# A change to a kernel

A Trainium2 kernel in raw Bass. Each change is traced through the code before it is run; then its result is given, and at the end why.

## The inputs

From the reference program:

~~~python
D_MODEL = 1024
BATCH = 1
SEQ = 256
DEPTH = 2
CHUNK = 64
Q_BLOCK = 128
EPS = 1e-6
MAX_OFFSET = 4096
HG_HEADS = 4
HG_DK = 128
HG_DV = 128
HG_WIDTH = HG_HEADS * HG_DV
MLA_HEADS = 8
MLA_NOPE = 64
MLA_ROPE = 32
MLA_V = 64
MLA_Q_LORA = 384
MLA_KV_LORA = 256
MLA_DQK = MLA_NOPE + MLA_ROPE
MLA_WIDTH = MLA_HEADS * MLA_V
ROPE_BASE = 10000.0
N_EXPERTS = 16
N_GROUPS = 4
EXPERTS_PER_GROUP = N_EXPERTS // N_GROUPS
TOPK_GROUPS = 1
TOP_K = 2
D_EXPERT = 512
IN_SIZES = (HG_HEADS * HG_DK,
            HG_HEADS * HG_DK,
            HG_HEADS * HG_DV,
            HG_WIDTH,
            MLA_Q_LORA,
            MLA_KV_LORA,
            MLA_ROPE,
            2 * D_MODEL)
IN_COLS = int(sum(IN_SIZES))
IN_SPLITS = tuple(int(v) for v in np.cumsum(IN_SIZES)[:-1])
LEFT_CHUNKS = 8
BAND_CHUNKS = LEFT_CHUNKS + 1
N_HEADS = 16
HEAD_DIM = D_MODEL // N_HEADS
REL_CLIP = 128
LRU_WIDTH = ((4 * D_MODEL // 3 + 127) // 128) * 128
N_LRU_BLOCKS = 16
LRU_C = 8.0
def setup_inputs(seed=0):
    out = dict(first_inputs(seed))
    for name, value in second_inputs(seed + 1).items():
        if name != "x":
            out[name + "_2"] = value
    return out
def setup_inputs(seed=0):
    import zlib
    import numpy as np
    out = dict(_drawn_inputs(seed))
    spreads = {}
    factors = {'norm1_g': 4.376,
     'hg_lb_logits': 4.016,
     'hg_norm_g': 3.82,
     'q_norm_g': 4.455,
     'kv_norm_g': 5.911,
     'final_g': 2.854,
     'lru_gate_a_b_2': 8.0,
     'lru_gate_x_b_2': 8.0,
     'kv_norm_g_2': 6.421,
     'kv_ada_b_2': 8.0,
     'k_norm_g_2': 8.0,
     'q_norm_g_2': 8.0,
     'rel_bias_2': 3.052}
    for name, (base, spread) in spreads.items():
        noise = np.random.default_rng([zlib.crc32(name.encode()), seed]).standard_normal(out[name].shape)
        drawn = base * np.exp(spread * noise) if base else spread * noise
        out[name] = __import__('jax').numpy.asarray(drawn.astype(out[name].dtype))
    for name, factor in factors.items():
        out[name] = (out[name] * factor).astype(out[name].dtype)
    return out
~~~

## The kernel

This version passes the check below. Parts that the changes do not touch are left out, as marked.

~~~python
from contextlib import ExitStack
import numpy as np
import concourse.bass as bass
from concourse import mybir
ALU = mybir.AluOpType
ACT = mybir.ActivationFunctionType
AX = mybir.AxisListType.X
F32 = mybir.dt.float32
F32R = mybir.dt.float32r
I32 = mybir.dt.int32
P = 128
D = 1024
T = 256
KT = D // P
TT = T // P
EPS = 1e-6
HH, DK = 4, 128
# ... lines 18 to 20 left out
NE, NG, DE = 16, 4, 512
# ... lines 22 to 28 left out
SLOTS, SLOT = 6, 4096
MIX_SLOTS = SLOTS - 1
PARTS, PART = 4, 1024
MODS = 6 * KT
AU = MODS * P // 512
EARLY = 4
LATE = AU - EARLY
# ... lines 36 to 49 left out
    at = 0
# ... lines 51 to 57 left out
NCOLS = _cols()
N1G, HGN, QNG, KVNG, N2G, LP = 0, 8, 12, 15, 17, 25
CONST = {}
def _const():
    at = 0
# ... lines 63 to 67 left out
NCONST = _const()
# ... lines 69 to 76 left out
RING = [0, 1, "ada0", "ada1", 2, "ada2", 3, "ada3", 4, "ada4", 5, "ada5", 6, "ada6", 7, "ada7", 8, "ada8", 9, 10, 11,
        "ada9", "ada10", "ada11", 12, 13, 14, 15]
AT = {u: i for i, u in enumerate(RING)}
# ... lines 80 to 83 left out
STATIC_IN = [len(range(s, len(RING), MIX_SLOTS)) for s in range(MIX_SLOTS)] + [0]
PER_LAYER = STATIC_IN
# ... lines 86 to 94 left out
        self.sem, self.names, self.n, self.given = sem, names, len(names), 0
    def one(self, name):
        assert self.names[self.given % self.n] == name, (self.names[self.given % self.n], name)
        self.given += 1
        return 1
    def at(self, name, turn=0):
        return turn * self.n + self.names.index(name) + 1
class Turns(Steps):
    def __init__(self, sem, names, first):
        super().__init__(sem, names)
        self.first = first
    def one(self, name):
        assert self.names[self.given % self.n] == name, (self.names[self.given % self.n], name)
        self.given += 1
        return 1
    def at(self, name, turn=0):
        return turn * self.n + (self.first + self.names.index(name) + 1)
FILL = ["hgate0", "hgate1", "cq0", "cq1", "ckv", "kr", "gates0", "gates1", "gates2",
        "gates3", "gates4", "gates5", "gates6", "gates7"]
W_PARTS = [(f"f{i // 2}", 0, P * i, P) for i in range(4)] + [(f"q{i // 2}", 1, P * i, P) for i in range(4)]
# ... lines 115 to 124 left out
def row(j):
# ... lines 126 to 182 left out
def transposed_act(nc, act, bank, PE, AC, l, tag, g, pT):
    act.wait_ge(PE.sem, PE.at(f"{tag}pT{g}", l))
    nc.scalar.activation(pT[:, 512 * g:512 * g + 512], bank(f"{tag}pT{g}")[:, :], ACT.Copy)\
        .then_inc(AC.sem, AC.one(f"{tag}pT{g}"))
def outputs_act(nc, act, bank, PE, AC, l, tag, o):
    for g in range(4):
        act.wait_ge(PE.sem, PE.at(f"{tag}ov{g}", l))
        for j in range(2):
            ins = nc.scalar.activation(o[VD * j:VD * j + VD, g, :],
                                       bank(f"{tag}ov{g}")[0:VD, T * j:T * j + T], ACT.Copy)
# ... lines 193 to 216 left out
def four(name):
    return [f"{name}{g}" for g in range(4)]
# ... lines 219 to 225 stand in the diff
    emptied("f0", "f1", "q0", "q1", "v0", "v1")
    fill = list(FILL)
# ... lines 228 to 234 left out
    s += six("e") + six("pT") + four("ov") + SQ2 + ["norm2", "router"] + four("rows") + SQ0 + ["next norm"]
    return s
# ... lines 237 to 243 stand in the diff
    for job in FILL[8:]:
        s += low(job)
# ... lines 246 to 263 left out
for n in range(NB):
    if n + 2 < NB and BLOCKS[n + 2][1] and pair_of(n + 2) not in PAIRS:
        PAIR_BEHIND[n] = pair_of(n + 2)
    elif n + 1 < NB and not BLOCKS[n][1] and BLOCKS[n][0] % 2 and BLOCKS[n][0] + 1 < NE:
# ... lines 268 to 296 left out
def last_mod_unit(j):
    if j < LATE + AU:
        return ("ada", 2 + (j >= LATE), KT, 0, 512 * (j + EARLY - AU * (j >= LATE)), 512)
# ... lines 300 to 341 left out
def program(nc, xT, positions, cols, consts, ext, w):
    pe1, act1, dve1 = pe_jobs(), act_steps(), dve_steps()
    with ExitStack() as ctx:
        sem = lambda name: ctx.enter_context(nc.semaphore(name))
# ... lines 346 to 348 left out
        ring = ctx.enter_context(nc.sbuf_tensor("ring", [P, SLOTS * SLOT], F32))
# ... lines 350 to 364 left out
        par = sb("par", NCOLS)
        con = sb("con", NCONST)
        posi = sb("posi", T, dt=I32)
        trig = sb("trig", 2 * T)
        lp = sb("lp", LP)
# ... lines 370 to 372 left out
        lbs = sb("lbs", 4 * HH)
        cact = sb("cact", 2 * KT)
# ... lines 375 to 381 left out
        zeros = ctx.enter_context(nc.sbuf_tensor("zeros", [P, 512], mybir.dt.bfloat16))
        lbl = sb("lbl", 2 * HH)
        wr_sb = sb("w_router", KT * NE)
# ... lines 385 to 390 left out
        ring_lo = nc.alloc_sbuf_tensor_at("ring_lo", [P, SLOTS * SLOT], F32R, offset=ring_at)
# ... lines 392 to 422 left out
        hgate = view(mix, 11264 + 16 * T, HH, T)
# ... lines 424 to 439 left out
        cond_now = view(hidden_sb, 0, KT, LATE + 31)
        cond_next = view(hidden_sb, KT * (LATE + 31), KT, EARLY + 31)
# ... lines 442 to 452 left out
        def w_hi(n):
            at = (SLOTS - 1) * SLOT + PART * (n % PARTS)
            return ring_lo[:, at:at + PART].rearrange("p (k c) -> p k c", k=KT)[:, :, 0:W_PARTS[n][3]]
        def w_unit(n, t):
            _, u, c0, width = W_PARTS[n]
            at = AT[u] % MIX_SLOTS * SLOT
            return t[:, at:at + KT * UNITS[u][3]].rearrange("p (k c) -> p k c", k=KT)[:, :, c0:c0 + width]
        def part_hi(j):
            return view(split_w, 2 * PART * (j % PARTS), KT, P)
        def part_lo(j):
            return view(split_w, 2 * PART * (j % PARTS) + PART, KT, P)
        def expert_weights(n):
            b = n % BUFFERS
            return xw if b == 2 else ring[:, 3 * SLOT * b:3 * SLOT * (b + 1)]
# ... lines 467 to 471 left out
        wr = view(wr_sb, 0, KT, NE)
        rbias = sb("router_bias", NE)[:, :]
# ... lines 474 to 476 left out
        sm = small[:, 96:640]
        nmax = [small[:, 96:120], small[:, 256:280]]
# ... lines 479 to 484 stand in the diff
        expert_full = [[sem(f"expert_{n}_{b}_full") for n in ("gate", "up", "down")] for b in range(BUFFERS)]
        cleared = sem("token_rows_cleared")
# ... lines 487 to 490 left out
        P0 = Steps(sem("prologue_pe"), ["row0", "row1", "norm", "row2", "row3", "columns"])
        A0 = Steps(sem("prologue_act"), ["c", "sq", "trig", "lb", "rows"])
        V0 = Steps(sem("prologue_dve"), ["zeros", "condition", "angles", "lb", "mods"])
        first_rows = mix[:, 4096:4608]
        rows_now = rs.rearrange("p a b -> p (a b)")
# ... lines 496 to 501 stand in the diff
        turning = [job for job in pe1 if job[1]]
        bank_of = {n: banks[i % 7] for i, (n, _) in enumerate(turning)}
        before = {n: turning[i - 7] for i, (n, _) in enumerate(turning) if i >= 7}
# ... lines 505 to 514 left out
        p2_, pT2 = [view(mix, 8192, 3072), ring[:, 3 * SLOT:3 * SLOT + 3072]], view(mix, 11264, 3072)
# ... lines 516 to 520 left out
        PR, AR, VR = Steps(sem("lru_pe_done"), [n for n, _ in R_JOBS]), Steps(sem("lru_act_done"), R_ACT), Steps(sem("lru_dve_done"), R_DVE)
        PA, AA, VA = Steps(sem("attn_pe_done"), [n for n, _ in A_JOBS]), Steps(sem("attn_act_done"), A_ACT), Steps(sem("attn_dve_done"), A_DVE)
        MLP = [(Turns(sem(f"mlp{i}_pe_done"), p, 2 * len(p)), Turns(sem(f"mlp{i}_act_done"), a, 2 * len(a)),
                Turns(sem(f"mlp{i}_dve_done"), v, 2 * len(v))) for i, (p, a, v) in enumerate(MLP_STEPS)]
# ... lines 525 to 528 left out
        y_rows = nc.dram_tensor("expert_out_rows", (CAP * (NE + XB), D), F32, kind="Internal").ap()
        R_BASE = [(i < EARLY) + 2 * PER_LAYER[i] for i in range(SLOTS)]
# ... lines 531 to 539 left out
        a_bank, a_old = banks_of(A_JOBS, 8)
        def heads(ap, n):
            return ap.unsqueeze(1).broadcast_to([ap.shape[0], n, ap.shape[1]])
# ... lines 543 to 554 stand in the diff
            def flat_slot(u, n):
# ... lines 556 to 563 stand in the diff
                        if u < EARLY:
                            sp.wait_ge(P0.sem, P0.at(f"row{u}"))
# ... lines 566 to 571 left out
                    else:
                        sp.wait_ge(PE.sem, PE.at(LAST_USE[u - MIX_SLOTS], l))
# ... lines 574 to 576 left out
                    s = u % MIX_SLOTS
                    sp.dma_start(flat_slot(s, width), unit_rows(w[name][at], height * c0, width)).then_inc(ring_full[s], 16)
                matrices = ("w_gate", "w_up", "w_down")
                def load(n, parts, which=None):
                    i, is_extra = BLOCKS[n]
                    for j in parts:
                        to = expert_weights(n)[:, SLOT * j:SLOT * j + SLOT]
                        m = w[matrices[j]][l:l + 1, bass.ds(which[0], 1) if is_extra else slice(i, i + 1)]
# ... lines 585 to 601 left out
                for n in range(BUFFERS, NB):
                    i, is_extra = BLOCKS[n]
                    which = None
                    if is_extra:
                        if i == 0:
                            sp.wait_ge(DV.sem, DV.at("rows of tokens", l))
                        e = sp.value_load(extra[0:1, i:i + 1], min_val=0, max_val=NE - 1)
# ... lines 609 to 615 left out
            for u, unit in enumerate(R_UNITS):
# ... lines 617 to 625 left out
                if len(unit) == 1:
                    sp.dma_start(slot(u, len(BAND), P), w[unit[0]].rearrange("p (n e) -> p n e", e=P))\
                        .then_inc(ring_full[s], 16)
                else:
# ... lines 630 to 632 left out
                    sp.dma_start(flat_slot(u, nk * n), unit_rows(src, at, nk * n)).then_inc(ring_full[s], 16)
            def mlp_units(layer, j, pair, waits):
                s1, s2 = MLP_SLOTS[layer][2 * pair:2 * pair + 2]
                waits(0)
                sp.dma_start(flat_slot(s1, SLOT), w["mlp_w1_2"][layer, bass.ds(j, 1)].rearrange("a p n -> p (a n)"))\
                    .then_inc(ring_full[s1], 16)
                waits(1)
                sp.dma_start(flat_slot(s2, SLOT), w["mlp_w2_2"][layer, bass.ds(j, 1)].rearrange("a p n -> p (a n)"))\
                    .then_inc(ring_full[s2], 16)
# ... lines 642 to 652 left out
            for u, unit in enumerate(A_UNITS):
# ... lines 654 to 660 left out
                if len(unit) == 1:
# ... lines 662 to 664 left out
                    src = bass.AP(rows.tensor, off, [[511, P], [P * 512, NH2], [1, n]])
                    sp.dma_start(slot(s, NH2, n), src).then_inc(ring_full[s], 16)
                else:
                    name, _, nk, _, c0, n = unit
                    sp.dma_start(flat_slot(s, nk * n), unit_rows(w[name][0], D * c0, nk * n)).then_inc(ring_full[s], 16)
# ... lines 670 to 685 left out
        def split_products(pe, out, hi, lo, x_hi, x_lo, start=False, stop=False, **kw):
            pe.matmul(out, hi, x_hi, start=start, stop=False, **kw)
            pe.matmul(out, hi, x_lo, start=False, stop=False, **kw)
            return pe.matmul(out, lo, x_hi, start=False, stop=stop, **kw)
# ... lines 690 to 703 left out
        def _(pe):
            pe.wait_ge(V0.sem, V0.at("zeros"))
            def full(u, l):
                s = AT[u] % MIX_SLOTS
                turn = AT[u] // MIX_SLOTS
                pe.wait_ge(ring_full[s], l * (16 * PER_LAYER[s]) + 16 * ((s < EARLY) + turn + 1))
            def tiles(bank, place, w_ap, c0, nk, rhs, width=P, halfway=None):
                for k in range(nk):
                    if halfway and k == nk // 2:
                        halfway()
# ... lines 714 to 720 stand in the diff
                    ins = pe.matmul(banks[7][g:g + 32, :], cond[:, k, at - j:at - j + 32], unit[:, k, :],
                                    start=(j == 0 and k < 4), stop=(j == n - 1 and k >= 4), skip_group_check=True)
# ... lines 723 to 726 left out
                return ins
            pe.wait_ge(V0.sem, V0.at("condition"))
# ... lines 729 to 734 stand in the diff
                pe.wait_ge(ring_full[u % SLOTS], 16 * (u // SLOTS + 1))
                condition_row(u, slot(u, KT, 512), EARLY, cond_now, LATE - 1).then_inc(P0.sem, P0.one(f"row{u}"))
            pe.wait_ge(A0.sem, A0.at("rows"))
            to_columns(banks[5], first_rows).then_inc(P0.sem, P0.one("columns"))
            for l in range(2):
                def job(name):
                    if name in before:
                        old, by = before[name]
                        who = AC if by == "act" else DV
                        pe.wait_ge(who.sem, who.at(old, l))
# ... lines 745 to 750 left out
                def pair_tiles(name, u, j0, rhs, nk, n=2, halfway=None):
                    b = job(name)
                    for i in range(n):
                        ins = tiles(b, i, slot(AT[u] % MIX_SLOTS, nk, UNITS[u][3]), P * (j0 + i), nk, rhs,
                                    halfway=halfway if i == 0 else None)
                    ins.then_inc(PE.sem, PE.one(name))
                def ada_row(j):
                    full(f"ada{j}", l)
                    cond, at = (cond_now, LATE - 1) if j < LATE else (cond_next, AU - 1)
# ... lines 760 to 770 stand in the diff
                        if k % 4 == 0:
                            pe.wait_ge(DV.sem, DV.at(f"h lo{k // 4}", l))
                        ins = pe.matmul(bank[:, 0:T], hi[:, k, :], hx_lo[:, k, :], start=False, stop=(k == KT - 1))
                    return ins
                def split_tiles(name):
                    b = job(name)
                    for i, n in enumerate(parts_of(name)):
# ... lines 778 to 784 stand in the diff
                                                 hx_hi[:, k, :], hx_lo[:, k, :], start=(k == 0), stop=(k == KT - 1))
                    ins.then_inc(PE.sem, PE.one(name))
                for name in ("f0", "f1", "q0", "q1"):
# ... lines 788 to 790 left out
                for n in parts_of("v1"):
                    pe.wait_ge(DV.sem, DV.at(f"lo{n}", l))
                v_hi = ring_lo[:, (SLOTS - 1) * SLOT:].rearrange("p (j k c) -> p k j c", j=PARTS, k=KT)
                at = AT[2] % MIX_SLOTS * SLOT
                v_lo = ring_lo[:, at:at + SLOT].rearrange("p (k j c) -> p k j c", k=KT, j=PARTS)
                for t in range(TT):
                    b = job(f"v{t}")
                    out = b[:, :].rearrange("p (j c) -> p j c", j=PARTS)
# ... lines 799 to 810 left out
                for i, name in enumerate(MASKED):
                    if i == 0:
                        pe.wait_ge(DV.sem, DV.at("fk", l))
                        pe.wait_ge(AC.sem, AC.at("q1", l))
# ... lines 815 to 817 left out
                    for t in range(TT):
                        b = job(f"{name} t{t}")
                        for h in range(HH):
# ... lines 821 to 826 left out
                for h in range(HH):
# ... lines 828 to 1026 left out
            def unit(u, base):
                s = A_SLOT[u] if base is A_BASE else u % SLOTS
                pe.wait_ge(ring_full[s], 16 * (base[s] + u // SLOTS + 1))
            def r_job(name):
                if name in r_old:
                    old, by = r_old[name]
                    who = AR if by == "act" else VR
                    pe.wait_ge(who.sem, who.at(old))
                return r_bank[name]
            def sum_squares(b, sq, n, A=None, names=None):
                for k in range(n):
                    if names and k % 2 == 0:
                        pe.wait_ge(A.sem, A.at(names[k // 2]))
# ... lines 1040 to 1042 left out
            pe.wait_ge(VR.sem, VR.at("h1 0"))
# ... lines 1044 to 1047 left out
            def lru_input(name, u0, i):
# ... lines 1049 to 1052 left out
                for j in range(min(2, LT - 2 * i)):
                    ins = tiles(b, j, slot(R_AT[u], KT, R_UNITS[R_AT[u]][5]), P * (2 * (i % 2) + j), KT, h_t,
                                halfway=None if u + i + j else lambda: pe.wait_ge(VR.sem, VR.at("h1 1")))
# ... lines 1056 to 1102 left out
            def mlp_pe(layer, h2):
                pe_steps, act_steps_, dve_steps_ = MLP[layer]
                pe.wait_ge(h2.sem, h2.at("h lo1"))
                pe.drain().then_inc(pe_steps.sem, pe_steps.first)
                clear_sums(pe)
                with pe.Fori(0, MLP_TURNS) as e:
                    for m in range(4):
                        pe.wait_ge(act_steps_.sem, act_steps_.at(*[("g3", e - 1), ("g1", e - 1),
                                                                   ("g2", e - 1), ("g0", e)][m]))
                        pe.wait_ge(dve_steps_.sem, dve_steps_.at(f"lo{m}", e))
                        column_part(pe, m, banks[MLP_BANK[m]][:, 0:T])\
                            .then_inc(pe_steps.sem, pe_steps.one(f"part{m}"))
                    for k in range(4):
                        pe.wait_ge(dve_steps_.sem, dve_steps_.at(f"he{k}", e))
                        pe.wait_ge(dve_steps_.sem, dve_steps_.at(f"lo{4 + k}", e))
# ... lines 1118 to 1120 left out
            def a_job(name):
                if name in a_old:
                    old, by = a_old[name]
                    who = AA if by == "act" else VA
                    pe.wait_ge(who.sem, who.at(old))
# ... lines 1126 to 1187 left out
        def _(pool):
            pool.wait_ge(PE.sem, PE.at("cross"))
            pieces = ROWS * D // (P * T)
            pool.dma_start(x_rows.rearrange("r d -> (r d)").rearrange("(p a n) -> p a n", p=P, n=T),
                           heads(as_f32(zeros[:, :]), pieces)).then_inc(cleared, 16)
            pieces = CAP * XB * D // (P * T)
            pool.dma_start(y_rows[CAP * NE:, :].rearrange("r d -> (r d)").rearrange("(p a n) -> p a n", p=P, n=T),
                           heads(as_f32(zeros[:, :]), pieces)).then_inc(cleared, 16)
            for l in range(2):
# ... lines 1197 to 1199 left out
                for i in range(4):
                    pool.indirect_dma_start(x_rows, bass.IndirectOffsetOnAxis(slots[:, i:i + 1], 0), tok[:, i % 2, :],
                                            None).then_inc(scattered, 16)
                pool.wait_ge(scattered, 64 * l + 64)
                def pair_rows(name):
                    r, i = PAIRS.index(name), int(name[2:])
                    if name.startswith("xx"):
                        at = CAP * (NE + i)
# ... lines 1208 to 1210 left out
                def store(n):
                    pool.wait_ge(MA.sem, MA.at(f"out{n}", l))
                    i, is_extra = BLOCKS[n]
                    at = CAP * (NE + i if is_extra else i)
# ... lines 1215 to 1238 left out
                for i in (0, 2, 1, 3):
                    pool.indirect_dma_start(ys[:, i, :], None, y_rows, bass.IndirectOffsetOnAxis(slots[:, i:i + 1], 0))                        .then_inc(ys_full[i % 2], 16)
# ... lines 1241 to 1246 left out
            act.drain()
            return rstd_exp(act, out)
# ... lines 1249 to 1255 stand in the diff
            act.wait_ge(V0.sem, V0.at("angles"))
            act.activation(trig[:, :], mix[:, 0:2 * T], ACT.Sin).then_inc(A0.sem, A0.one("trig"))
            act.wait_ge(V0.sem, V0.at("lb"))
            act.preload_act_table_set(LN_EXP)
            act.activation(lbs[:, 0:2 * HH], lbs[:, 0:2 * HH], ACT.Exp).then_inc(A0.sem, A0.one("lb"))
            act.wait_ge(P0.sem, P0.at("norm"))
# ... lines 1262 to 1267 stand in the diff
                    half = slice(4 * i, 4 * i + 4)
                    act.activation(h_hi[:, half, :], h_t[:, half, :], ACT.Copy).then_inc(A.sem, A.one(f"h hi{i}"))
            for l in range(2):
                def emptied(name, out, func, rows=P, width=512, **kw):
                    act.wait_ge(PE.sem, PE.at(name, l))
                    src = bank_of[name][0:rows, 0:width]
                    if len(out.shape) == 3:
# ... lines 1275 to 1294 stand in the diff
                    emptied(f"q{i}", two(qf, i), ACT.Silu)
                for i in range(2):
                    emptied(f"v{i}", vt[:, i, :], ACT.Copy)
                def fill(name):
# ... lines 1299 to 1303 left out
                    elif name == "kr":
                        act.wait_ge(PE.sem, PE.at(name, l))
# ... lines 1306 to 1312 stand in the diff
                        emptied(name, cq[:, 0:2, :], ACT.Copy)
                    else:
                        emptied(name, ckv, ACT.Copy)
# ... lines 1316 to 1318 left out
                emptied("cross", cross, ACT.Copy, scale=DK ** -0.5)
# ... lines 1320 to 1322 left out
                emptied("o0", two(oraw, 0), ACT.Copy)
                emptied("o1", two(oraw, 1), ACT.Copy)
# ... lines 1325 to 1342 left out
                for i in range(4):
                    emptied(f"q up{i}", q_a[0:DQK, 2 * i:2 * i + 2, :], ACT.Copy, rows=DQK)
                for i in range(4):
                    emptied(f"k up{i}", k_a[0:NOPE, 2 * i:2 * i + 2, :], ACT.Copy, rows=NOPE)
                for i in range(2):
                    emptied(f"v up{i}", v_a[:, i, :], ACT.Copy)
                act.wait_ge(PE.sem, PE.at(f"ada{AU - 1}", l))
                act.wait_ge(DV.sem, DV.at("cn", l))
                act.activation(rows_now, banks[7][:, :], ACT.Copy).then_inc(AC.sem, AC.one("ada rows"))
# ... lines 1352 to 1362 left out
                emptied("router", scores, ACT.Sigmoid, width=TT * NE)
                for i in range(4):
                    emptied(f"rows{i}", tok[:, i // 2, 512 * (i % 2):512 * (i % 2) + 512], ACT.Copy)
                def token_rows(name):
                    act.wait_ge(MP.sem, MP.at(name, l))
                    for j in range(2):
                        ins = act.activation((xxT if name.startswith("xx") else xpT)[:, 4 * j:4 * j + 4, :],
                                             banks[5 + j][:, :].rearrange("p (k n) -> p k n", k=4), ACT.Copy)
# ... lines 1371 to 1376 left out
                def hidden_rows(n):
                    act.wait_ge(MP.sem, MP.at(f"hT{n}", l))
                    act.activation(hTs[n % 2], banks[4][:, 0:256].rearrange("p (j n) -> p j n", j=2), ACT.Copy)\
                        .then_inc(MA.sem, MA.one(f"hT{n}"))
                def expert_out(n):
# ... lines 1382 to 1384 left out
                    act.activation(outs[n % 2], banks[2 + n % 2][:, :], ACT.Copy).then_inc(MA.sem, MA.one(f"out{n}"))
# ... lines 1386 to 1397 left out
                for t in range(TT):
                    act.wait_ge(ys_full[t], l * 32 + 32)
                    act.activation(ys[:, t, :], ys[:, t, :], ACT.Copy, scale=wts[:, t:t + 1])\
                        .then_inc(MA.sem, MA.one(f"y{t}"))
# ... lines 1402 to 1407 stand in the diff
                if len(ready) == 1:
                    act.wait_ge(V.sem, ready[0])
                    act.activation(h_t, x_t, ACT.Square).then_inc(A.sem, A.one(sq[0]))
                else:
                    for i in range(4):
                        act.wait_ge(V.sem, ready[i])
                        act.activation(h_t[:, 2 * i:2 * i + 2, :], x_t[:, 2 * i:2 * i + 2, :], ACT.Square)\
                            .then_inc(A.sem, A.one(sq[i]))
                act.wait_ge(Pj.sem, Pj.at(name))
                rstd(act, bank[name], rs[:, 0, :], D).then_inc(A.sem, A.one(name))
# ... lines 1418 to 1429 left out
            for i in range(6):
                lru_tiles("xr", i, xr[:, :, 3:T + 3], ACT.Copy)
# ... lines 1432 to 1455 left out
            act.activation(cqkv[:, 0:512], banks[7][:, :], ACT.Copy).then_inc(AR.sem, AR.one("mod rows"))
            norm_act(AR, VR, PR, r_bank, SQ2, "norm2", [VR.at(f"out{i}") for i in range(4)])
            round_stream(AR, VR)
            def mlp_act(layer, base):
                pe_steps, act_steps_, dve_steps_ = MLP[layer]
                act.drain().then_inc(act_steps_.sem, act_steps_.first)
                with act.Fori(0, MLP_TURNS // 2) as it:
                    for pair in range(2):
                        e = it * 2 + pair
                        slots = MLP_SLOTS[layer][2 * pair:2 * pair + 2]
                        def round_part(j):
                            pe_turn = e - 1 if j < 4 else e
                            act.wait_ge(pe_steps.sem, pe_steps.at(f"part{(j + 4) % 8}", pe_turn))
                            if j % 4 == 0:
                                s = slots[j // 4]
                                act.wait_ge(ring_full[s], it * 16 + 16 * (base[s] + 1))
                            act.activation(part_hi(j), mlp_raw(slots, j), ACT.Copy)\
                                .then_inc(act_steps_.sem, act_steps_.one(f"hi{j}"))
# ... lines 1474 to 1485 left out
            def taken(name, out):
# ... lines 1487 to 1490 left out
                act.activation(out, src, ACT.Copy).then_inc(AA.sem, AA.one(name))
# ... lines 1492 to 1537 left out
        def routing():
# ... lines 1539 to 1541 left out
            def cols(*shape):
# ... lines 1543 to 1609 left out
            return one, two, both, cols
        def places(one, two, both, cols, counts):
            tt, ts, stt = nc.vector.tensor_tensor, nc.vector.tensor_scalar, nc.vector.scalar_tensor_tensor
            wait = nc.vector.drain
            line = lambda: cols(1, NE).rearrange("p a e -> p (a e)")
            seen = counts[:, 0:TT * NE].rearrange("p (t e) -> p t e", t=TT)
            total = counts[:, TT * NE:(TT + 1) * NE]
# ... lines 1617 to 1623 left out
            nc.vector.tensor_tensor_scan(upto, ones[:, 0:NE], more, 0.0, ALU.mult, ALU.add)
            wait()
            tt(first, upto, more, ALU.subtract)
            passed = cols(XB, NE)
            tt(passed, upto.unsqueeze(1).broadcast_to([P, XB, NE]),
               const("extras").unsqueeze(2).broadcast_to([P, XB, NE]), ALU.is_le)
            wait()
            stt(first, first, float(CAP), const("more"), ALU.mult, ALU.add)
            which = cols(XB, 1).rearrange("p w a -> p (w a)")
            nc.vector.tensor_reduce(which, passed, AX, ALU.add)
            over = cols(TT, NE)
# ... lines 1635 to 1637 left out
            ts(extra[:, 0:XB], which, NE - 1.0, None, ALU.min)
            ts(extra[:, XB:2 * XB], which, NE - 0.5, None, ALU.is_lt)
# ... lines 1640 to 1647 left out
            at = cols(2 * TT, 1).rearrange("p w a -> p (w a)")
# ... lines 1649 to 1653 left out
        def _(dve):
# ... lines 1655 to 1657 left out
            nc.vector.memset(epsb[:, 1:2], 1.0)
            dve.drain()
# ... lines 1660 to 1666 stand in the diff
                return nc.vector.tensor_copy(cond[:, :, at:at + 1], c.unsqueeze(2))
            def columns_of(out, bank, j, n):
                src = bank[:, :].rearrange("p (m g j) -> p j m g", m=4, g=4)[:, j:j + n]
# ... lines 1670 to 1675 stand in the diff
            ts(ang, ang, const("freq"), None, ALU.mult)
            dve.drain()
# ... lines 1678 to 1695 left out
            a0, a1 = col("lb", 0, HH), col("lb", HH, HH)
            top = small[:, 0:HH]
            tt(top, a0, a1, ALU.max)
            dve.drain()
            tt(lbs[:, 0:HH], a0, top, ALU.subtract)
            tt(lbs[:, HH:2 * HH], a1, top, ALU.subtract).then_inc(V0.sem, V0.one("lb"))
            dve.wait_ge(A0.sem, A0.at("lb"))
            e0, e1, total = small[:, 4:8], small[:, 8:12], small[:, 12:16]
            tt(total, lbs[:, 0:HH], lbs[:, HH:2 * HH], ALU.add)
# ... lines 1705 to 1707 left out
            tt(e0, lbs[:, 0:HH], total, ALU.mult)
            tt(e1, lbs[:, HH:2 * HH], total, ALU.mult)
            dve.drain()
            tt(lbs[:, 0:HH], e0, e0, ALU.subtract)
            tt(total, e0, e1, ALU.add)
            dve.drain()
            tt(lbs[:, 2 * HH:3 * HH], total, e0, ALU.subtract)
            dve.drain()
# ... lines 1716 to 1722 stand in the diff
            tt(modn[:, 0:2 * KT], modn[:, 0:2 * KT], col("ada_b", 0, 2 * KT), ALU.add)
            dve.drain().then_inc(V0.sem, V0.one("mods"))
            def modulated(src, gain_scale, shift, r, V, names):
                for i, name in enumerate(names):
# ... lines 1727 to 1732 left out
                    ins.then_inc(V.sem, V.one(name))
            def stream_lo(V, A, turn=0):
                for i in range(2):
                    dve.wait_ge(A.sem, A.at(f"h hi{i}", turn))
                    half = slice(4 * i, 4 * i + 4)
                    tt(h_lo[:, half, :], h_t[:, half, :], as_f32(h_hi[:, half, :]), ALU.subtract)\
# ... lines 1739 to 1767 stand in the diff
                nc.vector.memset(bwd, 1.0)
                for h in range(HH):
                    ts(fwd[:, h, :], fwd[:, h, :], lbl[:, HH + h:HH + h + 1], lbl[:, h:h + 1], ALU.mult, ALU.add)
                dve.drain()
                ts(kf, fwd, -1.0, 1.0, ALU.mult, ALU.add).then_inc(DV.sem, DV.one("fk"))
# ... lines 1773 to 1781 left out
                def pair_sums(i, first):
                    name = MASKED[i]
                    mask = heads(const("pair")[:, P * i:P * i + P], HH)
                    for t in range(TT):
                        dve.wait_ge(PE.sem, PE.at(f"{name} t{t}", l))
                        out = pairs[t] if first else tmps[t]
                        ins = tt(out, bank(f"{name} t{t}")[:, :].rearrange("p (h n) -> p h n", h=HH),
# ... lines 1789 to 1796 left out
                rest_of("q1")
                rest_of("v1")
                dve.drain()
                dve.wait_ge(AC.sem, AC.at("q1", l))
# ... lines 1801 to 1803 left out
                for i, n in enumerate(LEVELS):
                    f, b = halves(fwd, n), halves(bwd, n)
                    nb = HH * T // (2 * n)
# ... lines 1807 to 1820 left out
                for k in range(3):
                    ts(cq[:, k, :], cq[:, k, :], lp[:, QNG + k:QNG + k + 1], None, ALU.mult)
# ... lines 1823 to 1928 left out
            condition(cond_last, WIDE - 1, cact[:, KT:2 * KT]).then_inc(VR.sem, VR.one("condition"))
# ... lines 1930 to 1982 left out
            def into_x(V, Pj, bank, g1):
                for i in range(4):
# ... lines 1985 to 1988 left out
                    ins.then_inc(V.sem, V.one(f"out{i}"))
# ... lines 1990 to 2004 left out
            def mlp_dve(layer):
                pe_steps, act_steps_, dve_steps_ = MLP[layer]
                dve.drain().then_inc(dve_steps_.sem, dve_steps_.first)
                with dve.Fori(0, MLP_TURNS // 2) as it:
                    for pair in range(2):
                        e = it * 2 + pair
                        slots = MLP_SLOTS[layer][2 * pair:2 * pair + 2]
                        def rest_of_part(j):
                            dve.wait_ge(act_steps_.sem, act_steps_.at(f"hi{j}", e))
                            tt(part_lo(j), mlp_raw(slots, j), as_f32(part_hi(j)), ALU.subtract)\
                                .then_inc(dve_steps_.sem, dve_steps_.one(f"lo{j}"))
# ... lines 2016 to 2045 left out
            for u, ap in ((6, bias_a[0:64, :, 64:P]), (7, bias_b[0:64, :, T - 64:T])):
                dve.wait_ge(ring_full[A_SLOT[u]], 16 * (A_BASE[A_SLOT[u]] + 2))
# ... lines 2048 to 2074 left out
def shape_constants():
    con = np.zeros((P, NCONST), np.float32)
# ... lines 2077 to 2112 left out
def kernel(**inputs):
# ... lines 2114 to 2116 left out
    cols = np.zeros((P, NCOLS), np.float32)
# ... lines 2118 to 2174 left out
~~~

## The check

Each version is built for the chip and then run in the instruction-level simulator with its race detector on. The run must end, and the outputs must be finite and agree with the reference within bounds. A version can fail by a data race, a semaphore race, a deadlock, NaN or inf, wrong values, a read of memory that it has not written, or a refusal by the build. The simulator fills memory that was never written with NaN and refuses most reads of bytes that still belong to an earlier tile.

## Change 1, to the kernel above

~~~diff
--- before.py
+++ after.py
@@ -219,7 +219,7 @@
 def value_jobs(tag=""):
     return [(n, "act") for n in six(f"{tag}pT") + four(f"{tag}ov")]
 def act_steps():
-    s = ["h hi0", "h hi1", "hi0", "hi1", "hi2", "hi3"]
+    s = ["h hi0", "h hi1", "hi2", "hi3"]
     def emptied(*jobs):
         for j in jobs:
             s.extend([j] + [f"hi{n}" for n in parts_behind(j)])
@@ -237,7 +237,7 @@
 def low(job):
     return [f"lo{n}" for n in parts_of(job)]
 def dve_steps():
-    s = ["h1 0", "h1 1", "lo0", "h lo0", "h lo1", "lo1"] + low("f1") + low("q0") + ["fk"] + low("q1") + low("v1")
+    s = ["h1 0", "h1 1", "h lo0", "h lo1"] + low("f1") + low("q0") + ["fk"] + low("q1") + low("v1")
     s += ["qk L1"] + low(FILL[0]) + ["diag t0", "diag t1"]
     for i, n in enumerate(LEVELS):
         s += [f"qk L{2 * n}"] + low(FILL[i + 1]) + [f"L{n} t0", f"L{n} t1"]
@@ -479,6 +479,7 @@
         sums = [small[:, 120:144], small[:, 280:304]]
         def as_f32(ap):
             return ap.bitcast(F32)
+        cols_loaded = sem("columns_loaded")
         loaded = sem("inputs_loaded")
         x_loaded = sem("x_loaded")
         ring_full = [sem(f"ring_full{i}") for i in range(SLOTS)]
@@ -496,6 +497,8 @@
         PE = Steps(sem("pe_done"), [n for n, _ in pe1] + ["next norm"])
         AC = Turns(sem("act_done"), act1, 1)
         DV = Steps(sem("dve_done"), dve1)
+        FH = Turns(sem("first_parts_rounded"), ["hi0", "hi1"], 0)
+        FL = Turns(sem("first_parts_rest_done"), ["lo0", "lo1"], 0)
         MA = Turns(sem("moe_act_done"), MOE_ACT, 0)
         MP = Turns(sem("moe_pe_done"), MOE_PE, 0)
         MV = Turns(sem("moe_dve_done"), MOE_DVE, 0)
@@ -543,12 +546,7 @@
         block = ctx.enter_context(nc.Block())
         @block.sync
         def _(sp):
-            sp.dma_start(par[:, :], cols).then_inc(loaded, 16)
-            sp.dma_start(con[:, :], consts).then_inc(loaded, 16)
-            sp.dma_start(wr, w["w_router"].rearrange("(k p) n -> p k n", p=P)).then_inc(loaded, 16)
-            sp.dma_start(rbias, w["router_bias"].rearrange("(a n) -> a n", a=1).to_broadcast([P, NE]))\
-                .then_inc(loaded, 16)
-            sp.dma_start(posi[:, :], positions.to_broadcast([P, T])).then_inc(loaded, 16)
+            sp.dma_start(par[:, :], cols).then_inc(cols_loaded, 16)
             ada = w["ada"]
             def unit_rows(m, at, n):
                 return m[at:at + P * n].rearrange("(p n) -> p n", p=P)
@@ -556,8 +554,13 @@
                 return ring[:, (u % SLOTS) * SLOT:(u % SLOTS) * SLOT + n]
             for u in range(EARLY):
                 sp.dma_start(flat_slot(u, SLOT), unit_rows(ada[0], D * 512 * u, SLOT)).then_inc(ring_full[u % SLOTS], 16)
-                if u == 0:
+                if u == 1:
                     sp.dma_start(x_t, xT).then_inc(x_loaded, 16)
+                    sp.dma_start(con[:, :], consts).then_inc(loaded, 16)
+            sp.dma_start(posi[:, :], positions.to_broadcast([P, T])).then_inc(loaded, 16)
+            sp.dma_start(wr, w["w_router"].rearrange("(k p) n -> p k n", p=P)).then_inc(loaded, 16)
+            sp.dma_start(rbias, w["router_bias"].rearrange("(a n) -> a n", a=1).to_broadcast([P, NE]))\
+                .then_inc(loaded, 16)
             for l in range(2):
                 for u, (name, height, c0, n) in enumerate(RING_UNITS):
                     if u < MIX_SLOTS:
@@ -714,7 +717,6 @@
                     ins = pe.matmul(bank[0:width, place * T:place * T + T], w_ap[:, k, c0:c0 + width],
                                     rhs[:, k, :], start=(k == 0), stop=(k == nk - 1))
                 return ins
-            pe.wait_ge(loaded, 16 * 5)
             def condition_row(j, unit, n, cond, at):
                 for k in range(KT):
                     g = 32 * (k % 4)
@@ -729,6 +731,7 @@
             for u in range(EARLY):
                 if u == 2:
                     pe.wait_ge(A0.sem, A0.at("sq"))
+                    pe.wait_ge(loaded, 16 * 4)
                     for k in range(KT):
                         ins = pe.matmul(banks[6][:, 0:T], ones, h_t[:, k, :], start=(k == 0), stop=(k == KT - 1))
                     ins.then_inc(P0.sem, P0.one("norm"))
@@ -760,11 +763,12 @@
                     condition_row(j, slot(AT[f"ada{j}"] % MIX_SLOTS, KT, 512), AU, cond, at).then_inc(PE.sem, PE.one(f"ada{j}"))
                 def first_tile(bank):
                     hi, lo = w_hi(0), w_unit(0, ring_lo)
-                    pe.wait_ge(AC.sem, AC.at("hi0", l))
-                    pe.wait_ge(AC.sem, AC.at("h hi1", l))
+                    pe.wait_ge(FH.sem, FH.at("hi0", l))
                     for k in range(KT):
+                        if k % 4 == 0:
+                            pe.wait_ge(AC.sem, AC.at(f"h hi{k // 4}", l))
                         pe.matmul(bank[:, 0:T], hi[:, k, :], hx_hi[:, k, :], start=(k == 0), stop=False)
-                    pe.wait_ge(DV.sem, DV.at("lo0", l))
+                    pe.wait_ge(FL.sem, FL.at("lo0", l))
                     for k in range(KT):
                         pe.matmul(bank[:, 0:T], lo[:, k, :], hx_hi[:, k, :], start=False, stop=False)
                     for k in range(KT):
@@ -778,7 +782,8 @@
                         if n == 0:
                             first_tile(b)
                             continue
-                        pe.wait_ge(DV.sem, DV.at(f"lo{n}", l))
+                        who = FL if n < 2 else DV
+                        pe.wait_ge(who.sem, who.at(f"lo{n}", l))
                         hi, lo = w_hi(n), w_unit(n, ring_lo)
                         for k in range(KT):
                             ins = split_products(pe, b[0:W_PARTS[n][3], T * i:T * i + T], hi[:, k, :], lo[:, k, :],
@@ -1249,7 +1254,7 @@
         @block.scalar
         def _(act):
             act.wait_ge(V0.sem, V0.at("zeros"))
-            act.wait_ge(loaded, 16 * 5)
+            act.wait_ge(cols_loaded, 16)
             act.activation(cact[:, :], col("c", 0, 2 * KT), ACT.Silu).then_inc(A0.sem, A0.one("c"))
             act.wait_ge(x_loaded, 16)
             act.activation(h_t, x_t, ACT.Square).then_inc(A0.sem, A0.one("sq"))
@@ -1262,6 +1267,15 @@
             rstd(act, banks[6], rs[:, 0, :], D).then_inc(AC.sem, AC.first)
             act.wait_ge(P0.sem, P0.at(f"row{EARLY - 1}"))
             act.activation(first_rows, banks[7][:, :], ACT.Copy).then_inc(A0.sem, A0.one("rows"))
+            def round_part(n, l, A=AC):
+                u = W_PARTS[n][1]
+                s = AT[u] % MIX_SLOTS
+                act.wait_ge(ring_full[s], l * (16 * PER_LAYER[s]) + 16 * ((s < EARLY) + AT[u] // MIX_SLOTS + 1))
+                act.activation(w_hi(n), w_unit(n, ring), ACT.Copy).then_inc(A.sem, A.one(f"hi{n}"))
+            def first_parts(l):
+                for n in range(2):
+                    round_part(n, l, FH)
+            first_parts(0)
             def round_stream(A, V, turn=0):
                 for i in range(2):
                     act.wait_ge(V.sem, V.at(H2[i], turn))
@@ -1275,20 +1289,15 @@
                         src = src.rearrange("p (a b) -> p a b", a=out.shape[1])
                     act.activation(out, src, func, **kw).then_inc(AC.sem, AC.one(name))
                     for n in parts_behind(name):
-                        round_part(n)
-                def round_part(n):
-                    u = W_PARTS[n][1]
-                    s = AT[u] % MIX_SLOTS
-                    act.wait_ge(ring_full[s], l * (16 * PER_LAYER[s]) + 16 * ((s < EARLY) + AT[u] // MIX_SLOTS + 1))
-                    act.activation(w_hi(n), w_unit(n, ring), ACT.Copy).then_inc(AC.sem, AC.one(f"hi{n}"))
+                        round_part(n, l)
                 def two(t, i, n=2):
                     return t[:, 2 * i:2 * i + n, :]
                 for i in range(2):
                     act.wait_ge(DV.sem, DV.at(f"h1 {i}", l))
                     half = slice(4 * i, 4 * i + 4)
                     act.activation(hx_hi[:, half, :], h_t[:, half, :], ACT.Copy).then_inc(AC.sem, AC.one(f"h hi{i}"))
-                for n in range(PARTS):
-                    round_part(n)
+                for n in range(2, PARTS):
+                    round_part(n, l)
                 for i in range(2):
                     emptied(f"f{i}", two(fwd, i), ACT.Sigmoid)
                 for i in range(2):
@@ -1306,7 +1315,7 @@
                         act.activation(krs[NOPE:DQK, :], bank_of[name][0:ROPE, 0:T], ACT.Copy)\
                             .then_inc(AC.sem, AC.one(name))
                         for n in parts_behind(name):
-                            round_part(n)
+                            round_part(n, l)
                     elif name == "cq1":
                         emptied(name, cq[:, 2:3, :], ACT.Copy, width=T)
                     elif name == "cq0":
@@ -1402,6 +1411,8 @@
                 for i in range(4):
                     act.wait_ge(DV.sem, DV.at(X2[i], l))
                     act.activation(two(h_t, i), two(x_t, i), ACT.Square).then_inc(AC.sem, AC.one(SQ0[i]))
+                if l == 0:
+                    first_parts(1)
                 act.wait_ge(PE.sem, PE.at("next norm", l))
                 rstd(act, banks[7], rs[:, 0, :], D).then_inc(AC.sem, AC.one("next norm"))
             def norm_act(A, V, Pj, bank, sq, name, ready):
@@ -1660,7 +1671,7 @@
             for i in range(NE):
                 nc.vector.memset(order[:, i:i + 1], float(NE - i))
             dve.drain().then_inc(V0.sem, V0.one("zeros"))
-            dve.wait_ge(loaded, 16 * 5)
+            dve.wait_ge(cols_loaded, 16)
             def condition(cond, at, c):
                 nc.vector.memset(cond, 0.0)
                 dve.drain()
@@ -1670,6 +1681,7 @@
                 nc.vector.tensor_reduce(out.rearrange("p (j m) -> p j m", m=4), src, AX, ALU.add)
             dve.wait_ge(A0.sem, A0.at("c"))
             condition(cond_now, LATE - 1, cact[:, 0:KT]).then_inc(V0.sem, V0.one("condition"))
+            dve.wait_ge(loaded, 16 * 4)
             ang, n = mix[:, 2 * T:3 * T], mix[:, 3 * T:4 * T]
             nc.vector.tensor_copy(ang, posi[:, :])
             dve.drain()
@@ -1716,7 +1728,22 @@
             for i in range(2):
                 ts(lbs[:, (2 * i + 1) * HH:(2 * i + 2) * HH], lbs[:, 2 * i * HH:(2 * i + 1) * HH], -1.0, 1.0,
                    ALU.mult, ALU.add)
+            def prepare(l):
+                nc.vector.tensor_copy(lp[:, :], par[:, l * LP:l * LP + LP])
+                nc.vector.tensor_copy(lbl[:, :], lbs[:, l * (2 * HH):(l + 1) * (2 * HH)])
+                condition(cond_now, LATE - 1, cact[:, 0:KT])
+                condition(cond_next, AU - 1, cact[:, l * KT:(l + 1) * KT])
+            def rest_of_part(n, l, V=DV):
+                who = FH if n < 2 else AC
+                dve.wait_ge(who.sem, who.at(f"hi{n}", l))
+                tt(w_unit(n, ring_lo), w_unit(n, ring), as_f32(w_hi(n)), ALU.subtract).then_inc(V.sem, V.one(f"lo{n}"))
+            def first_rests(l):
+                for n in range(2):
+                    rest_of_part(n, l, FL)
             dve.wait_ge(x_loaded, 16)
+            dve.wait_ge(P0.sem, P0.at(f"row{EARLY - 1}"))
+            prepare(0)
+            first_rests(0)
             dve.wait_ge(P0.sem, P0.at("columns"))
             columns_of(modn[:, 0:2 * KT], banks[5], 0, EARLY)
             dve.drain()
@@ -1739,29 +1766,24 @@
                         .then_inc(V.sem, V.one(f"h lo{i}"))
             for l in range(2):
                 bank = lambda name: bank_of[name]
-                nc.vector.tensor_copy(lp[:, :], par[:, bass.ds(l * LP, LP)])
-                nc.vector.tensor_copy(lbl[:, :], lbs[:, bass.ds(l * (2 * HH), 2 * HH)])
+                if l:
+                    prepare(l)
                 nc.vector.tensor_copy(mod[:, 0:2 * KT], modn[:, 0:2 * KT])
-                condition(cond_now, LATE - 1, cact[:, 0:KT])
-                condition(cond_next, AU - 1, cact[:, bass.ds(l * KT, KT)])
+                dve.drain()
                 stt(amod[:, 0:KT], mod[:, KT:2 * KT], 1.0, lp[:, N1G:N1G + KT], ALU.add, ALU.mult)
                 dve.drain()
+                if l:
+                    first_rests(l)
                 dve.wait_ge(AC.sem, AC.at("next norm", l - 1))
                 modulated(x_t, amod[:, 0:KT], mod[:, 0:KT], rs[:, 0, :], DV, ["h1 0", "h1 1"])
-                def rest_of_part(n):
-                    dve.wait_ge(AC.sem, AC.at(f"hi{n}", l))
-                    tt(w_unit(n, ring_lo), w_unit(n, ring), as_f32(w_hi(n)), ALU.subtract)\
-                        .then_inc(DV.sem, DV.one(f"lo{n}"))
                 def rest_of(job):
                     for n in parts_of(job):
-                        rest_of_part(n)
-                rest_of_part(0)
+                        rest_of_part(n, l)
                 for i in range(2):
                     dve.wait_ge(AC.sem, AC.at(f"h hi{i}", l))
                     half = slice(4 * i, 4 * i + 4)
                     tt(hx_lo[:, half, :], h_t[:, half, :], as_f32(hx_hi[:, half, :]), ALU.subtract)\
                         .then_inc(DV.sem, DV.one(f"h lo{i}"))
-                rest_of_part(1)
                 rest_of("f1")
                 rest_of("q0")
                 dve.wait_ge(AC.sem, AC.at("f1", l))
~~~

### Trace

1. Hunks in order.
 - `act_steps`/`dve_steps`: hi0, hi1 leave AC; lo0, lo1 leave DV.
 - New semaphores `columns_loaded`, `first_parts_rounded` (FH) and `first_parts_rest_done` (FL).
 - Sync: `par` moves to `cols_loaded`; `con`, posi, wr and rbias stay on `loaded`, issued later.
 - PE: the wait of 80 on `loaded` goes, and a wait of 64 comes before the `ones` matmuls. `first_tile` and `split_tiles` wait on FH and FL.
 - ACT: waits on `cols_loaded`; `round_part` is hoisted; `first_parts(0)` runs after the first rows, and `first_parts(1)` before layer 0's `next norm` rstd.
 - DVE: `cols_loaded` first, `loaded` 64 before the angles. `prepare` and `first_rests` are hoisted, and layer 0's `prepare` runs right after the `lbs` computation. In the layer loop a drain is added.

2. Load counts. `loaded` receives con, posi, wr and rbias: 4 x 16 = 64, and both waiters ask for `16 * 4`, the full total, so no partial DMA completion can satisfy them. `cols_loaded` receives 16 from one DMA, and ACT and DVE ask for 16. The Trainium skill's DMA page says only the full count means the data landed, and these waits ask for exactly that.

3. Does anyone read `con` too early? PE rows 0 and 1 use `cond_now` and the ring, guarded by V0 "condition" and `ring_full`. `ones` is first read at u == 2 after 64. `to_columns` is later on the same queue. DVE reads `posi` and `const("freq")` after 64. ACT's `cact` reads `par` after 16, and its Sin waits V0 "angles". The printed early readers are covered.

4. Step names. ACT increments after the change: AC.first = 1, then h hi0, h hi1, then `range(2, PARTS)` gives hi2, hi3, which matches `["h hi0", "h hi1", "hi2", "hi3"]`. DVE gives h1 0, h1 1, h lo0, h lo1, then low("f1"), also a match. FH has two names: layer 0 gives 1 and 2, layer 1 gives 3 and 4; `at` returns turn*2+index+1, the same. FL likewise. The assertion in `one` holds.

5. Parts 0 and 1 in layer 0. Both come from unit 0: AT[0] = 0, s = 0, and the wait is 16*((0 < 4) + 0 + 1) = 32, so ada row 0 plus unit 0. The unit load into slot 0 waits `P0.at("row0")`. `w_hi(0)` and `w_hi(1)` begin at columns 5*4096 = 20480 and 21504, in slot 5, which the four EARLY loads in slots 0 to 3 do not touch. DVE writes the remainder in place in slot 0 after FH has reached n+1, and PE reads `lo` after FL. Parts 0 and 1 take columns 0 to 127 and 128 to 255 of the unit, so DVE's write for part 0 does not meet ACT's read of part 1. Ordered.

6. Parts 0 and 1 in layer 1. Slot 5 is the down-weight of expert buffer 1 (`ring[:, 3*SLOT:6*SLOT]`). ACT reaches `first_parts(1)` after every expert output copy, the ys scalings and the DV X2 waits; an output copy follows the PE job that read its weights. Thus slot 5's reader is finished. `ring_full[0]` there asks for PER_LAYER[0]*16 + 32. The wait that guards unit 0's layer 1 load sits in left-out lines; nothing printed makes it depend on `next norm`, so no cycle follows.

7. PE now starts the `hi` products on h hi0 and takes h hi1 at k == 4: `AC.at(f"h hi{k // 4}", l)` with k = 0 and 4. Each half covers four k tiles, so k = 0..3 reads the first half only. The `lo` sweep reads both halves after both waits. Closed.

8. `prepare(0)` rewrites `cond_now`, which PE reads in the four rows. The added `P0.at(f"row{EARLY - 1}")` is row3, the last such read; the memset follows it. `condition` drains between memset and column copy. The next PE use of the conditions comes in the layer, behind DV waits and later DVE drains. Closed.

9. `prepare(0)` also reads `lbs`. What stands immediately before it on DVE?
 `dve.drain()`
 `for i in range(2): ts(lbs[:, (2*i+1)*HH:(2*i+2)*HH], ...)`
 `dve.wait_ge(x_loaded, 16)`
 `dve.wait_ge(P0.sem, P0.at(f"row{EARLY - 1}"))`
 `tensor_copy(lp, par[...])`
 `tensor_copy(lbl[:, :], lbs[:, 0:8])`
 With HH = 4, trip 0 writes `lbs[:, 4:8]` and trip 1 writes `lbs[:, 12:16]`. The copy reads columns 0 to 7, so columns 4 to 7 overlap trip 0's write. The drain before the loop covers `lbs[:, 0:4]` only.

10. Is that read ordered by something else? Neither `ts` carries a `then_inc`. `x_loaded` comes from a DMA. P0 row3 comes from PE, whose chain holds V0 "zeros", V0 "condition", A0 "sq" and `loaded`, all independent of these `ts`. No semaphore carries the completion back. Before the change the loop was followed by the columns wait, `columns_of` and `dve.drain()` ahead of the layer's `lbl` copy, so that drain did the ordering. The first drain now is inside `condition(cond_now, ...)`, after the `lbl` copy.

11. Could program order on one engine suffice? The Trainium skill's VectorE page says the automatic pipeline DRAIN is not a data-visibility fence and that a same-engine read-after-write needs care; it also measured that one intervening op removes the stale read. Here trip 1's `ts` and the `lp` copy stand between, so silicon values would likely be right. That is timing, not a synchronising edge. The surrounding code places an explicit drain at each such dependency (`tensor_copy(ang, posi)` then drain then `ts(ang, ...)`), and the check has a race detector.

12. Remaining DVE places. In layer 0 `lp` is read by `stt(amod...)` behind several drains. In layer 1 `prepare(1)` reads `lbs` long after its writes, and the new `dve.drain()` covers `mod` and `lp` before `stt`. `first_rests(1)` follows a drain and waits FH 3 and 4, which ACT gives before it waits for PE's `next norm`; no cycle.

13. Weighing: counts, names, slot reuse and loads close. The undrained `lbs[:, 4:8]` write followed by the `lbl` copy is on every schedule, because it is fixed program order with no edge. Values would probably be correct, so the forecast is a report by the race detector.

Verdict before the run: it fails with a data race (chance of passing: 16 in 100).

### Result

The version failed with a data race.

~~~text
RaceCondition: Single-core race (core 0)
READ(lbs) without proper synchronization with prior op WRITE(lbs) which is DVE instruction #49, but this READ is only synchronized with DVE instructions through #48.
Prior Instruction I-9772 : DVE TensorScalarPtr out=[dt.float32@lbs_set+4:[[16, 128], [1, 4]]] in=[dt.float32@lbs_set:[[16, 128], [1, 4]], -1, 1] op0=AluOpType.mult reverse0=False op1=AluOpType.add reverse1=False apply_transpose=False is_tensor_scalar_addr=False is_scalar_tensor_tensor=False is_tensor_tensor_scan=False negate_second_output=False 
Current Instruction I-9777 : DVE TensorCopy out=[dt.float32@lbl_set:[[8, 128], [1, 8]]] in=[dt.float32@lbs_set:[[16, 128], [1, 8]]] 
~~~

## Trying a fix

Step 9 found it. The message's WRITE at `lbs_set+4`, four columns wide, is trip 0 of the `ts` loop, DVE instruction #49; the READ is `prepare(0)`'s `lbl` copy of columns 0 to 7, synchronized only through #48. A drain between them must supply the order.

~~~diff
--- before.py
+++ after.py
@@ -1743,4 +1743,5 @@
             dve.wait_ge(x_loaded, 16)
             dve.wait_ge(P0.sem, P0.at(f"row{EARLY - 1}"))
+            dve.drain()
             prepare(0)
             first_rests(0)
~~~

The drain stands after both `ts` writes and before `prepare(0)` reads `lbs`, so #49 and the other trip are complete at the `lbl` copy. It changes no semaphore count, step name or allocation, and cannot deadlock. `prepare(1)` comes after later drains and needs nothing. The remaining risk is a second fault that this early stop hid, chiefly in the hoisted `first_parts(1)` and its reuse of slot 5, whose guards partly lie in left-out lines. Chance of passing: 77 in 100.

The patched version passed the check.

The run confirms that one `dve.drain()` ahead of `prepare(0)` closes the reported read, and that the check finds no second fault behind it; the patched version was not run on a chip. It cures the fault by supplying the missing order and keeps the hoist.

## Why change 1 failed

The deciding rule comes from the message: a DVE read after a DVE write of the same bytes needs explicit synchronization. The Trainium skill's VectorE page agrees that the automatic DRAIN is no visibility fence. It also measured that one intervening DVE op removes the stale read, and two stand here, so a chip would likely read correctly. Before the change, the `dve.drain()` calls after `columns_of` and after the `ada_b` add protected the copy. Not run on a chip.

The trace in hindsight. The forecast was right, and steps 9 and 10 decided it. Step 9 has one false phrase: the drain before the loop "covers `lbs[:, 0:4]` only". It also covers the write of `lbs[:, 8:12]`, though the layer 0 copy does not read that. Step 6 rested on left-out lines for the output copies' PE waits and for the layer 1 load guard. The result settles step 11's doubt: the race detector does not count intervening ops as order. In the patched version, with only the drain added, the check found no fault in the moved loads or in the FH and FL waits.

To carry over. When a block of Vector work is hoisted to just behind the code that computes its inputs, list the drains and semaphore waits it used to follow, and check each read, column by column, against every earlier write on the same engine that neither a drain nor a semaphore wait now covers.
